# A change to a kernel

A Trainium2 kernel in raw Bass. Each change is traced through the code before it is run; then its result is given, and at the end why.

## The inputs

From the reference program:

~~~python
D_MODEL = 1024
BATCH = 1
SEQ = 2048
DEPTH = 1
DEC_BATCH = 8
DEC_SEQ = 8
PAST_LEN = 4096
PAGE_SIZE = 128
HEAD_DIM = 64
H_A = 4
H_B = 6
H_C = 6
D_A = H_A * HEAD_DIM
D_B = H_B * HEAD_DIM
D_C = H_C * HEAD_DIM
D_MIX = D_A + D_B + D_C
D_FF = 4 * D_MODEL
DILATIONS = ((128, 1), (512, 4), (2048, 16))
MAX_WINDOW = 2048
BLK = 128
MLSTM_CHUNK = 128
RMS_EPS = 1e-6
SB_BIAS_INIT = -8.0
PROJ_SIZES = (D_A, D_A, D_A, D_A, H_A, H_A, D_B, D_B, D_B, D_C, D_C, D_C)
PROJ_COLS = sum(PROJ_SIZES)
kernel_name = 'hymba_mlstm_dilated_stickbreaking_step'
_drawn_inputs = setup_inputs
def setup_inputs(seed: int = 0) -> dict:
    key = jax.random.key(seed)
    ks = jax.random.split(key, 24)
    nrm = jax.random.normal
    n_pages = PAST_LEN // PAGE_SIZE
    n_phys = (DEC_BATCH * n_pages * 5) // 4
    wb = min(MAX_WINDOW, PAST_LEN)
    page_table = jax.random.permutation(ks[9], n_phys)[:DEC_BATCH * n_pages]
    page_table = page_table.reshape(DEC_BATCH, n_pages).astype(jnp.int32)
    return {
        'x_prompt': nrm(ks[0], (BATCH, SEQ, D_MODEL), jnp.float32),
        'x_sample': nrm(ks[1], (DEC_BATCH, DEC_SEQ, D_MODEL), jnp.float32),
        'state_mlstm_c': 0.1 * nrm(ks[2], (DEPTH, DEC_BATCH, H_A, HEAD_DIM, HEAD_DIM), jnp.float32),
        'state_mlstm_n': 0.5 * nrm(ks[3], (DEPTH, DEC_BATCH, H_A, HEAD_DIM), jnp.float32),
        'state_mlstm_m': 0.5 * nrm(ks[4], (DEPTH, DEC_BATCH, H_A), jnp.float32),
        'cache_win_k': nrm(ks[5], (DEPTH, DEC_BATCH, wb, H_B, HEAD_DIM), jnp.float32),
        'cache_win_v': nrm(ks[6], (DEPTH, DEC_BATCH, wb, H_B, HEAD_DIM), jnp.float32),
        'cache_sb_k': nrm(ks[7], (DEPTH, n_phys, PAGE_SIZE, H_C, HEAD_DIM), jnp.float32),
        'cache_sb_v': nrm(ks[8], (DEPTH, n_phys, PAGE_SIZE, H_C, HEAD_DIM), jnp.float32),
        'page_table': page_table,
        'w_in': nrm(ks[10], (DEPTH, D_MODEL, PROJ_COLS), jnp.float32) * D_MODEL ** -0.5,
        'b_igate': 0.1 * nrm(ks[11], (DEPTH, H_A), jnp.float32),
        'b_fgate': 3.0 + 0.1 * nrm(ks[12], (DEPTH, H_A), jnp.float32),
        'b_sb': SB_BIAS_INIT + 0.1 * nrm(ks[21], (DEPTH, H_C), jnp.float32),
        'g_mlstm': 1.0 + 0.05 * nrm(ks[13], (DEPTH, D_A), jnp.float32),
        'w_out': nrm(ks[14], (DEPTH, D_MIX, D_MODEL), jnp.float32) * D_MIX ** -0.5,
        'g_pre_mix': 1.0 + 0.05 * nrm(ks[15], (DEPTH, D_MODEL), jnp.float32),
        'g_post_mix': 1.0 + 0.05 * nrm(ks[16], (DEPTH, D_MODEL), jnp.float32),
        'g_pre_mlp': 1.0 + 0.05 * nrm(ks[17], (DEPTH, D_MODEL), jnp.float32),
        'g_post_mlp': 1.0 + 0.05 * nrm(ks[18], (DEPTH, D_MODEL), jnp.float32),
        'w_up': nrm(ks[19], (DEPTH, D_MODEL, D_FF), jnp.float32) * D_MODEL ** -0.5,
        'w_down': nrm(ks[20], (DEPTH, D_FF, D_MODEL), jnp.float32) * D_FF ** -0.5,
    }
def setup_inputs(seed=0):
    import zlib
    import numpy as np
    out = dict(_drawn_inputs(seed))
    spreads = {}
    factors = {'b_sb': 8.0}
    for name, (base, spread) in spreads.items():
        noise = np.random.default_rng([zlib.crc32(name.encode()), seed]).standard_normal(out[name].shape)
        drawn = base * np.exp(spread * noise) if base else spread * noise
        out[name] = __import__('jax').numpy.asarray(drawn.astype(out[name].dtype))
    for name, factor in factors.items():
        out[name] = (out[name] * factor).astype(out[name].dtype)
    return out
~~~

## The kernel

This version passes the check below. Parts that the changes do not touch are left out, as marked.

~~~python
from contextlib import ExitStack
import concourse.bass as bass
from concourse import mybir
F32 = mybir.dt.float32
F32R = mybir.dt.float32r
I32 = mybir.dt.int32
ALU = mybir.AluOpType
ACT = mybir.ActivationFunctionType
AX = mybir.AxisListType
P = 128
D = 1024
KD = D // P
# ... lines 13 to 15 left out
SEQ = 2048
NT = SEQ // P
# ... lines 18 to 23 left out
PAGES, PAGE = 32, 128
# ... lines 25 to 46 left out
    def sb(self, name, shape, dt=F32):
        return self.ctx.enter_context(self.nc.sbuf_tensor(f"{self.phase}_{name}", shape, dt))
    def at(self, name, shape, place, dt=F32):
        n = 4
        for x in shape[1:]:
            n *= x
        tile = self.nc.alloc_sbuf_tensor_at(f"{self.phase}_{name}", shape, dt, offset=place[0])
        place[0] += -(-n // 32) * 32
        assert place[0] <= place[1]
        return tile
    def ps(self, name, shape):
        return self.ctx.enter_context(self.nc.psum_tensor(f"{self.phase}_{name}", shape, F32))
    def sem(self, name):
        self.sems.append(self.nc.alloc_semaphore(f"{self.phase}_{name}"))
        return self.sems[-1]
# ... lines 62 to 72 left out
def project_phase(nc, A, S, O, F):
    TILES = NT + 1
    WIDE = 3 * NC
    with ExitStack() as ctx:
        m = Mem(nc, ctx, "p1")
        WH, WL, first_free = [None, None], [None, None], []
# ... lines 79 to 83 left out
        WS = [m.sb(f"WS{i}", [P, WIDE]) for i in range(2)]
# ... lines 85 to 93 left out
        PT = [m.sb(f"PT{i}", [P, WIDE]) for i in range(2)]
# ... lines 95 to 192 left out
        h_out = [m.sem(f"h_out{i}") for i in range(3)]
# ... lines 194 to 210 left out
        RAW = PT + WS
# ... lines 212 to 314 left out
        def _(sp):
# ... lines 316 to 322 left out
            def tokens(t):
                if t >= 2:
                    sp.wait_ge(ss_ok, t - 1)
                if t < NT:
                    sp.dma_start(X[t % 2][:, :], A["x_prompt"][t * P:(t + 1) * P, :]).then_inc(x_in[t % 2], 16)
                    return
                for half in range(2):
                    sp.dma_start(X[t % 2][half * NS:(half + 1) * NS, :], A["x_sample"][:, :]).then_inc(x_in[t % 2], 16)
# ... lines 331 to 451 left out
        def _(act):
# ... lines 453 to 460 left out
            def high(t):
                act.wait_ge(turned, t + 1)
                if t >= 3:
                    act.wait_ge(mm_ok, 3 * (t - 2))
                    act.wait_ge(h_out[t % 3], 32 * (t // 3))
                for h in range(2):
                    ins = act.activation(HH[t % 3][:, 4 * h:4 * h + 4, :], HP[:, h, :].rearrange("p (k t) -> p k t", k=4), ACT.Copy)
                ins.then_inc(hi_ok, 1)
                if t == 0:
                    for k in range(2, KD):
                        scaled(k)
                act.activation(X[t % 2][:, :], X[t % 2][:, :], ACT.Square, accum_out=ss[:, t:t + 1]).then_inc(ss_ok, 1)
                act.wait_ge(ss_ok, t + 1)
                act.activation(ms[:, t:t + 1], ss[:, t:t + 1], ACT.Sqrt, scale=1.0 / D, bias=eps[:, :]).then_inc(ms_ok, 1)
# ... lines 475 to 547 left out
        def _(dve):
# ... lines 549 to 559 left out
            def low(t):
# ... lines 561 to 880 left out
class FirstPair:
    CH = 512
# ... lines 883 to 885 left out
        self.first = self.last - 8 * SEQ - 32
# ... lines 887 to 890 left out
    def load(self, eng, S, q):
        cols = slice(q * self.CH, (q + 1) * self.CH)
        eng.dma_start(self.Q[:, cols], S["qkT"][GC, :, cols]).then_inc(self.first_in[q], 16)
        eng.dma_start(self.K[:, cols], S["qkT"][GC + 3, :, cols]).then_inc(self.first_in[q], 16)
class FirstHead:
# ... lines 896 to 902 left out
    def load(self, eng, S):
        for dst, src in ((self.Q, S["qkT"][GB]), (self.K, S["qkT"][GB + 3])):
            for a in range(2):
                eng.dma_start(dst[a * HD:(a + 1) * HD, :], src[0:HD, 0:SEQ]).then_inc(self.qk_in, 16)
def stick_prompt_phase(nc, A, S, O, F, H):
    CH, QT_ = 512, 4
# ... lines 909 to 928 left out
    with ExitStack() as ctx:
# ... lines 930 to 937 left out
        T = [m.sb(f"T{i}", [P, CH]) for i in range(NT_)]
        m.sb("apart", [P, (F.last - nc.sbuf_base + 3) // 4])
# ... lines 940 to 997 left out
        def _(sp):
            def store(n):
                g, c = divmod(n, SEQ // CH)
                sp.wait_ge(y_ok, n + 1)
                sp.dma_start(S["yT"][g + 5:g + 6, :, c * CH:(c + 1) * CH].rearrange("a p t -> p (a t)"), YS[n % 2][:, :]).then_inc(y_out[n % 2], 16)
            def load(g):
                i = g % 2
                if g >= 2:
                    sp.wait_ge(av_ok, opening[4 * (g - 1)])
                sp.dma_start(Q[i][:, :], S["qkT"][g + GC:g + GC + 1, :, 0:SEQ].rearrange("a p t -> p (a t)")).then_inc(qkv_in[i], 16)
                sp.dma_start(K[i][:, :], S["qkT"][g + GC + 3:g + GC + 4, :, 0:SEQ].rearrange("a p t -> p (a t)")).then_inc(qkv_in[i], 16)
                sp.dma_start(V[i][:, :, :], O["p_sv"][:, g * P:(g + 1) * P].rearrange("(b p) n -> p b n", p=P)).then_inc(qkv_in[i], 16)
# ... lines 1010 to 1020 left out
        def _(act):
# ... lines 1022 to 1034 left out
            def evict(v, h):
# ... lines 1036 to 1039 left out
                act.activation(T[(2 * v + h) % NT_][:, a:CH], TP[h][:, a:CH], ACT.Copy).then_inc(ta_ok, 1)
# ... lines 1041 to 1057 left out
        def _(dve):
# ... lines 1059 to 1081 left out
            def evict(v, h):
# ... lines 1083 to 1086 left out
                dve.tensor_copy(T[(2 * v + h) % NT_][:, a:CH], TP[h][:, a:CH]).then_inc(tv_ok, 1)
# ... lines 1088 to 1146 left out
def dilated_prompt_phase(nc, A, S, O, T, H):
# ... lines 1148 to 1161 left out
    def tokens(x, b, u, first, n):
        if b == 0:
            return x[:, (u + first) * P:(u + first + n) * P]
        if b == 1:
            lo = (u // 4 + first) * P
            return x.rearrange("p (m f) -> p f m", f=4)[:, u % 4, lo:lo + n * P]
        return x.rearrange("p (m f) -> p f m", f=16)[:, u, :]
    def pieces(b, u):
# ... lines 1170 to 1185 left out
    with ExitStack() as ctx:
# ... lines 1187 to 1256 left out
        def _(sp):
            def load_qk(h):
# ... lines 1259 to 1261 left out
                for dst, src in ((Q[i], S["qkT"][GB + g]), (K[i], S["qkT"][GB + 3 + g])):
                    for a in range(2):
                        sp.dma_start(dst[a * HD:(a + 1) * HD, :], src[d, 0:SEQ]).then_inc(qk_in[i], 16)
# ... lines 1265 to 1297 left out
            for i in range(2):
                sp.wait_ge(H.y_out[i], 16 * 6)
# ... lines 1300 to 1361 left out
        def _(act):
# ... lines 1363 to 1376 left out
            def high(h, i):
                c = slice(i * 512, (i + 1) * 512)
                if h == 0 and i == 0:
                    act.wait_ge(H.qk_in, 64)
                elif i == 0:
                    act.wait_ge(qk_in[h % 3], 64 * (h // 3 + (h % 3 > 0)))
                    if h >= 2:
                        act.wait_ge(sa_ok, upto(h - 2, CY - 1))
                act.activation(QH[h % 2][:, c], Q[h % 3][:, c], ACT.Copy)
                act.activation(KH[h % 2][:, c], K[h % 3][:, c], ACT.Copy).then_inc(h_ok, 1)
# ... lines 1387 to 1545 left out
class SampleState:
# ... lines 1547 to 1550 left out
        self.first = place[0]
# ... lines 1552 to 1568 left out
    def load(self, eng, A, S):
        eng.dma_start(self.X[:, :], S["nat"][SEQ:SEQ + NS, KA:QB]).then_inc(self.loaded, 16)
        eng.dma_start(self.QT[:, :, :], S["qkT"][0:2, :, SEQ:SEQ + NS].rearrange("g p t -> p g t")).then_inc(self.loaded, 16)
        for h in range(2):
            half = slice(h * HD, (h + 1) * HD)
            eng.dma_start(self.KZ[half, h, :, :], S["qkT"][2:4, half, SEQ:SEQ + NS].rearrange("g p t -> p g t")).then_inc(self.loaded, 16)
        eng.dma_start(self.bias[:, 0:HA], row_bcast(A["b_igate"], NS)).then_inc(self.loaded, 16)
        eng.dma_start(self.bias[:, HA:2 * HA], row_bcast(A["b_fgate"], NS)).then_inc(self.loaded, 16)
        eng.dma_start(self.C0[0:HD, :, :, :], A["state_c"].rearrange("b h e d -> e b h d")).then_inc(self.loaded, 16)
        eng.dma_start(self.C0[HD:HD + 1, :, :, :], A["state_n"].rearrange("(a b) h d -> a b h d", a=1)).then_inc(self.loaded, 16)
        eng.dma_start(self.gm[:, :, :].rearrange("p h e -> p (h e)"), row_bcast(A["g_mlstm"], NS)).then_inc(self.loaded, 16)
        for q in range(DB):
            eng.dma_start(self.mr[q * DT:(q + 1) * DT, :], A["state_m"][q:q + 1, :].broadcast_to([DT, HA])).then_inc(self.loaded, 16)
# ... lines 1582 to 1622 left out
class CachedWindow:
# ... lines 1624 to 1641 left out
        self.first = nc.sbuf_base + 4 * DB * PAGES + 2 * 4 * PagedCache.NP * NC
# ... lines 1643 to 1662 left out
    def load(self, eng, b, dst, src, landed):
        i, seq = b % self.NK, src[b, :, :]
        far = seq[0:1536, :].rearrange("(n r) c -> n r c", r=16)[:, 0:8, :]
        eng.dma_start(dst[i][:, 0:4, :], far[0:64].rearrange("n (a j) c -> n a (j c)", a=2)).then_inc(landed[i], 16)
        eng.dma_start(dst[i][:, 4:6, :], far[64:96].rearrange("n (a j) c -> n a (j c)", a=4)).then_inc(landed[i], 16)
        eng.dma_start(dst[i][:, 6:self.TL, :], seq[1536:WIN, :].rearrange("(p j) c -> p j c", j=4)).then_inc(landed[i], 16)
# ... lines 1669 to 1678 left out
        m.sb("apart", [P, (W.end - nc.sbuf_base + 3) // 4])
# ... lines 1680 to 1918 left out
class PagedCache:
    NP, NG, EARLY = 8, 4, 4
# ... lines 1921 to 1933 left out
    def load(self, eng, dst, src, landed, pages, q):
        for r in range(self.NP):
            eng.dma_start(dst[q][:, r, :], src[bass.ds(pages[self.NP - 1 - r], 1), :, :].rearrange("a p c -> p (a c)")).then_inc(landed[q], 16)
# ... lines 1937 to 1951 left out
def dilated_sample_phase(nc, A, S, O, W, G):
    PAIRS, HT_, TL, HW = 3, 2 * DT, W.TL, 32
# ... lines 1954 to 1959 left out
    with ExitStack() as ctx:
# ... lines 1961 to 1963 left out
        m.sb("apart", [P, (W.end - nc.sbuf_base + 3) // 4])
# ... lines 1965 to 1968 left out
        PT = [m.sb(f"PT{i}", [P, TL + 1, R]) for i in range(2)]
# ... lines 1970 to 1988 left out
        def _(pool):
            pool.wait_ge(G.t_in, 16)
            for i, q in enumerate((3, 0, 1, 2)):
                pages = G.pages_of(mybir.EngineType.Pool, 0, q)
                pool.wait_ge(ok["av"], DB - G.EARLY + i + 1)
                G.load(pool, G.V, A["cache_sb_v"], G.v_in, pages, q)
        @block.sync
        def _(sp):
# ... lines 1997 to 2002 left out
            for i, q in enumerate((3, 0, 1, 2)):
                pages = G.pages_of(mybir.EngineType.SP, 0, q)
                sp.wait_ge(ok["kt_ps"], (DB - G.EARLY + i + 1) * NBANK)
# ... lines 2006 to 2180 left out
def stick_sample_phase(nc, A, S, O, W, G, E):
    NP, PAIRS, HT_ = G.NP, 3, 2 * DT
    NG, C = PAGES // NP, PAIRS * HT_
# ... lines 2184 to 2186 left out
    with ExitStack() as ctx:
# ... lines 2188 to 2199 left out
        EE = m.sb("E", [P, NP, C])
        L = [m.sb(f"L{i}", [P, NP, C]) for i in range(2)]
        SL = [m.sb(f"SL{i}", [P, NP + 1, C]) for i in range(2)]
        AR = m.sb("AR", [P, NP, C])
        T = [m.sb(f"T{i}", [P, NP, PAIRS, HW]) for i in range(2)]
        SI = m.sb("SI", [P, DB, C])
# ... lines 2206 to 2351 left out
        def _(dve):
# ... lines 2353 to 2396 left out
            dve.tensor_copy(BB[:, 1:NP, :], BB[:, 0:1, :].broadcast_to([P, NP - 1, C])).then_inc(bb_ok, 1)
# ... lines 2398 to 2413 left out
            for n in range(N):
# ... lines 2415 to 2428 left out
                src = SI[:, b, :] if q == 0 else SL[1 - s][:, NP, :]
                dve.tensor_copy(SL[s][:, 0, :], src).then_inc(s_ok, 1)
# ... lines 2431 to 2451 left out
        def _(pe):
# ... lines 2453 to 2546 left out
            values(N - 1)
# ... lines 2548 to 2554 stand in the diff
        self.mem = m = Mem(nc, ctx, "fc", kept=True)
        H, low, top = self.H, -(-nc.sbuf_base // 32) * 32, nc.sbuf_usable_end // 32 * 32
        self.TH, self.TL = [None] * 4, [None] * 4
        self.first = top - 8 * 7 * 4 * H
        split = [self.first, top]
        for kk in (3, 2, 1, 0):
            self.TL[kk] = m.at(f"TL{kk}", [P, 7, H], split, F32R)
            self.TH[kk] = m.at(f"TH{kk}", [P, 7, H], split, F32R)
# ... lines 2563 to 2570 stand in the diff
        self.raw_in, self.tt_ok, self.th_ok, self.tl_ok = (m.sem(x) for x in ("raw_in", "tt_ok", "th_ok", "tl_ok"))
        self.ahead = top - 12 * D
        early = [self.ahead, top]
        later = [low, low + 20 * D]
# ... lines 2575 to 2578 left out
        self.w_in = [m.sem(f"w_in{i}") for i in range(6)]
    def tokens(self, eng, S, t):
# ... lines 2581 to 2601 stand in the diff
        pool.tensor_tensor(C[1][:, :], b[3], C[0][:, :], ALU.subtract).then_inc(self.tt_ok, 1)
        pool.tensor_tensor(C[2][:, :], b[3], b[1], ALU.subtract).then_inc(self.tt_ok, 1)
        pool.wait_ge(self.tt_ok, 4 * kk + 2)
        pool.tensor_tensor(C[3][:, :], b[2], C[1][:, :], ALU.subtract).then_inc(self.tt_ok, 1)
    def high(self, act, kk):
# ... lines 2607 to 2630 stand in the diff
        ident = m.sb("ident", [P, P])
        Y = [m.sb("Y", [P, KD, P]), E.Y[1]]
        YH = [m.sb(f"YH{i}", [P, KD, P], F32R) for i in range(2)]
        YL = [m.sb(f"YL{i}", [P, KD, P], F32R) for i in range(2)]
        X = [m.sb(f"X{i}", [P, D]) for i in range(2)]
        X1 = [m.sb(f"X1{i}", [P, D]) for i in range(2)]
# ... lines 2637 to 2642 stand in the diff
        HP = m.ps("HP", [P, 2, 512])
        w_in = E.w_in + [m.sem(f"w_in{i}") for i in range(6, KD)]
# ... lines 2645 to 2651 left out
        yl_ok = m.sem("yl_ok")
# ... lines 2653 to 2661 left out
        x1_out, h_out = E.x1_out, E.h_out
        block = ctx.enter_context(nc.Block(no_gpsimd_drain=True))
        TILES = NT + 1
# ... lines 2665 to 2667 left out
        def _(sp):
            def load_w(k):
                sp.dma_start(W[k][:, :], A["w_out"][k * P:(k + 1) * P, :]).then_inc(w_in[k], 16)
            def load(t):
                s, cols = t % 2, slice(t * P, t * P + P)
                if t >= 2:
                    sp.wait_ge(yl_ok, t - 1)
                if t == NT:
                    sp.wait_ge(E.s_out, 32)
                sp.dma_start(Y[s][:, :, :], S["yT"][:, :, cols].rearrange("g p t -> p g t")).then_inc(y_in[s], 16)
# ... lines 2678 to 2693 left out
            for t in range(TILES):
                s = t % 2
                if t + 2 < TILES:
                    load(t + 2)
                    load_x(t + 2)
                sp.wait_ge(x1_ok, t + 1)
                sp.dma_start(S["x1"][t * P:t * P + P, :], X1[s][:, :]).then_inc(x1_out[s], 16)
                sp.wait_ge(h_ok, t + 1)
                sp.dma_start(S["hT"][:, :, t * P:t * P + P].rearrange("g p t -> p g t"), H[s][:, :, :]).then_inc(h_out[s], 16)
                if t == 6:
                    sp.wait_ge(wl_ok, 2 * KD)
                    sp.wait_ge(E.s_out, 32)
                    for i in range(2):
# ... lines 2707 to 2712 stand in the diff
        @block.gpsimd
        def _(pool):
            def high(t):
                s = t % 2
                if t == 0:
                    pool.wait_ge(E.y_in[0], 16)
                else:
                    pool.wait_ge(y_in[s], 16 * ((t + 1) // 2))
                if t >= 2:
                    pool.wait_ge(z_ok, t - 1)
                pool.tensor_copy(YH[s][:, :, :], y_tile(t)[:, :, :]).then_inc(yh_ok, 1)
            for t in range(TILES):
                high(t)
                if t == 0:
                    pool.memset(eps[:, :], EPS).then_inc(consts, 1)
                    pool.memset(ident[:, :], 0.0).then_inc(consts, 1)
                    pool.wait_ge(consts, 2)
                    pool.affine_select(out=ident[:, :], in_=ident[:, :], compare_op=ALU.not_equal, fill=1.0, base=0,
# ... lines 2731 to 2736 stand in the diff
                cols = slice(half * 512, half * 512 + 512)
                for k in range(KD):
# ... lines 2739 to 2741 left out
            for t in range(TILES):
                s = t % 2
                act.wait_ge(z_ok, t + 1)
                if t >= 2:
                    act.wait_ge(turned, t - 1)
# ... lines 2747 to 2752 stand in the diff
                act.activation(st[s][:, 4:5], st[s][:, 3:4], ACT.Sqrt, scale=1.0 / D, bias=eps[:, :]).then_inc(root_ok, 1)
                if t in (8, 11, 14):
                    E.high(act, (t - 8) // 3)
        @block.vector
        def _(dve):
            def low(t):
                s = t % 2
                dve.wait_ge(yh_ok, t + 1)
                dve.tensor_tensor(YL[s][:, :, :], y_tile(t)[:, :, :], YH[s][:, :, :].bitcast(F32), ALU.subtract).then_inc(yl_ok, 1)
            for half in range(2):
                cols = slice(half * 512, half * 512 + 512)
                for k in range(KD):
                    if half == 0 and k == 1:
                        low(0)
                    dve.wait_ge(wh_ok, half * KD + k + 1)
                    dve.tensor_tensor(WL[:, k, cols], W[k][:, cols], WH[:, k, cols].bitcast(F32), ALU.subtract).then_inc(wl_ok, 1)
            low(1)
            dve.wait_ge(g_in, 32)
            for t in range(TILES):
# ... lines 2772 to 2775 left out
                if t >= 2:
                    dve.wait_ge(x1_out[s], 16 * (t // 2))
# ... lines 2778 to 2780 left out
                dve.wait_ge(x_in[s], 16 * (t // 2 + 1) + (16 if t == NT else 0))
# ... lines 2782 to 2787 stand in the diff
                dve.tensor_scalar(XN[s][:, :], X1[s][:, :], st[s][:, 5:6], None, ALU.mult).then_inc(xn_ok, 1)
                if t in (8, 11, 14):
# ... lines 2790 to 2795 stand in the diff
                for h in range(2):
                    ins = dve.tensor_tensor(H[s][:, 4 * h:4 * h + 4, :], HP[:, h, :].rearrange("p (k t) -> p k t", k=4),
# ... lines 2798 to 2800 left out
        def _(pe):
            def project(t):
                s = t % 2
                pe.wait_ge(yl_ok, t + 1)
                if t >= 2:
                    pe.wait_ge(v_ok, t - 1)
                for h in range(2):
                    cols = slice(h * 512, h * 512 + 512)
                    for k in range(KD):
# ... lines 2810 to 2812 left out
                        pe.matmul(Z[s][:, h, :], YH[s][:, k, :], WL[:, k, cols], start=False, stop=False)
# ... lines 2814 to 2830 left out
def mlp_phase(nc, A, S, O, E):
    CH, H = 704, 352
    NCH = (SEQ + NS) // CH
    TILES = NT + 1
    PAIRS, GRP = KF // 2, 2
    NG = PAIRS // GRP
    RW, RB, AHEAD = 4, 3, 3
# ... lines 2838 to 2841 left out
    SUMS = ("S1", "S3", "S2", "S4")
    def prepared(c, kk):
        return 7 * (4 * c + kk - E.EARLY if c else kk - E.EARLY)
# ... lines 2845 to 2878 left out
    with ExitStack() as ctx:
# ... lines 2880 to 2882 left out
        m.sb("apart", [P, (E.low + 16 * D - nc.sbuf_base + 3) // 4])
# ... lines 2884 to 2886 left out
        RAW = [m.sb(f"RAW{i}", [P, 4, H]) for i in range(2)]
        SC = m.sb("SC", [P, 4, 4, P])
        WD = [m.sb(f"WD{i}", [P, 4, P]) for i in range(RB)]
        WH = [m.sb(f"WH{i}", [P, 4, P], F32R) for i in range(RW)]
        WL = [m.sb(f"WL{i}", [P, 4, P], F32R) for i in range(RW)]
        UH = [m.sb(f"UH{i}", [P, 2, CH], F32R) for i in range(3)]
        UL = [m.sb(f"UL{i}", [P, 2, CH], F32R) for i in range(3)]
        V = m.sb("V", [P, H])
        C = [m.sb(f"C{i}", [P, H]) for i in range(4)]
        acc = m.sb("acc", [P, KD, CH])
        st = [m.sb(f"st{i}", [P, 3]) for i in range(2)]
        assert nc.sbuf_base <= E.first
        UP = [m.ps(f"UP{i}", [P, 2, 512]) for i in range(2)]
        DP = [m.ps(f"DP{i}", [P, 2, 512]) for i in range(2)]
# ... lines 2901 to 2907 stand in the diff
        tt_ok = m.sem("tt_ok")
        th_ok = m.sem("th_ok")
        tl_ok = m.sem("tl_ok")
# ... lines 2911 to 2933 left out
        def up_bank(i):
            return UP[i // 2][:, i % 2, 0:H]
        def down_bank(i):
            return DP[i % 4 // 2][:, i % 2, 0:H]
# ... lines 2938 to 2945 stand in the diff
                return RAW[0][:, :, :].rearrange("p a n -> p (a n)")[:, 0:D]
# ... lines 2947 to 2949 left out
        def work_tile(c, q):
            return RAW[1 - q % 2 if c == NCH - 1 else 1][:, :, :].rearrange("p a n -> p (a n)")[:, 0:D]
        def added_by_pool(c, q):
            return c == NCH - 1 and q % 2 == 0
        def added(eng, c, q):
# ... lines 2955 to 2957 left out
                eng.wait_ge(y_ok, c * TQ + (q + 1) // 2)
# ... lines 2959 to 2968 stand in the diff
                return WD[down_block(c, x, i) % RB][:, :, :]
# ... lines 2970 to 2974 left out
        def weight_ready(eng, w):
# ... lines 2976 to 2979 left out
            elif LHS[i][0] == "S":
                eng.wait_ge(sc_ok, 4 * pair(c, x) + SUMS.index(LHS[i]) + 1)
# ... lines 2982 to 2987 left out
        def _(sp):
# ... lines 2989 to 2995 left out
            def down(d):
# ... lines 2997 to 3000 left out
                    sp.wait_ge(wl_ok, number["D", c0, r0 // KD, r0 % KD] + 1)
# ... lines 3002 to 3011 stand in the diff
                sp.dma_start(x_tile(c, q)[0:rows, :], S["x1"][c * CH + q * P:c * CH + q * P + rows, :]).then_inc(x_in, 16)
# ... lines 3013 to 3020 stand in the diff
                if kind == "U" and x == 0 and c:
                    sp.wait_ge(tl_ok, prepared(c + 1, 0))
                    load_x(c - 1, 0)
                for i in range(7 if kind == "U" else KD):
                    if kind == "D":
# ... lines 3026 to 3028 left out
                        if x == NG - 1 and c + 1 < NCH and i in (2, 4):
                            kk = i // 2 + 1
                            sp.wait_ge(tl_ok, prepared(c + 1, kk - 1))
                            load_h(c + 1, kk, raw_in[kk % 2])
# ... lines 3033 to 3041 left out
                if kind == "U" and x == 10 and c == 0:
                    for s in range(2):
                        sp.wait_ge(E.x1_out[s], 16 * (TILES // 2 + (s < TILES % 2)))
                        sp.wait_ge(E.h_out[s], 16 * (TILES // 2 + (s < TILES % 2)))
# ... lines 3046 to 3057 left out
        def _(pool):
# ... lines 3059 to 3063 left out
            def tokens(c, kk):
                n, t = prepared(c, kk), prepared(c, kk) // 7 * 4
                pieces_in(pool, c, kk)
                b = [piece(c, kk, j) for j in range(4)]
                last = None
                for e, (out, x, y) in enumerate(((C[0], b[1], b[0]), (C[1], b[3], C[0][:, :]), (C[2], b[3], b[1]), (C[3], b[2], C[1][:, :]))):
                    if c and kk:
                        pool.wait_ge(tl_ok, n - 7 + e + 1)
                    elif c and e == 0:
                        pool.wait_ge(ul_ok, 4 * c * PAIRS)
                    if e == 1:
                        pool.wait_ge(tt_ok, t + 1)
# ... lines 3076 to 3083 stand in the diff
                        tokens(c + 1, kk)
            pool.wait_ge(x_in, 16 * NCH * TQ)
# ... lines 3086 to 3091 left out
        def _(act):
            act.dma_start(g_post[:, :], row_bcast(A["g_post_mlp"], P)).then_inc(g_in, 16)
            def move(i):
                b, j = divmod(i, 8)
                rows = (WIN - DT) // 8
                for dst, src in (("s_wk", "cache_win_k"), ("s_wv", "cache_win_v")):
                    to = O[dst][b:b + 1, j * rows:(j + 1) * rows, :].rearrange("b (a w) c -> (b a) (w c)", w=5)
                    of = A[src][b:b + 1, j * rows + DT:(j + 1) * rows + DT, :].rearrange("b (a w) c -> (b a) (w c)", w=5)
                    act.dma_start(to, of).then_inc(moved, 16)
            def high(w):
                if w >= len(units):
                    return
                if w >= RW:
                    act.wait_ge(mm_ok, w - RW + 1)
                weight_ready(act, w)
                act.activation(WH[w % RW][:, :, :], weight_block(w), ACT.Copy).then_inc(wh_ok, 1)
            def tokens(c, kk, e):
                name = operands(c)[e]
                if c:
                    act.wait_ge(mm_ok, number["U", c - 1, PAIRS - 1, 6] + 1)
                if name[0] == "T":
                    i = int(name[1])
                    act.wait_ge(tt_ok, prepared(c, kk) // 7 * 4 + i)
                    src = C[i - 1][:, :]
                else:
                    pieces_in(act, c, kk)
                    src = piece(c, kk, {"B11": 0, "B21": 2, "B22": 3}[name])
                act.activation(TH[kk][:, RHS.index(name), :], src, ACT.Copy).then_inc(th_ok, 1)
            def hidden(c, p, k):
# ... lines 3121 to 3138 left out
                act.activation(UH[u % 3][:, f, n * H:(n + 1) * H], t, ACT.Copy).then_inc(uh_ok, 1)
# ... lines 3140 to 3144 left out
            def first_sum(c, g, j, n):
                i = ((c * NG + g) * KD + j) * 2 + n
                if n == 0:
# ... lines 3148 to 3156 stand in the diff
                t, rows = c * TQ + q, rows_of(c, q)
                act.wait_ge(turned, t + 1)
# ... lines 3159 to 3166 left out
                    act.wait_ge(consts, 3)
                act.activation(st[t % 2][0:rows, 1:2], st[t % 2][0:rows, 0:1], ACT.Sqrt, scale=1.0 / D,
# ... lines 3169 to 3177 stand in the diff
                    w = number[kind, c, x, i]
                    high(w + AHEAD)
# ... lines 3180 to 3192 left out
                    else:
                        if x == NG - 1 and c + 1 < NCH:
                            for e in range(4) if i % 2 == 0 else range(4, 7):
                                tokens(c + 1, i // 2, e)
# ... lines 3197 to 3211 left out
        def _(dve):
            def sums(c, p, names):
                u = pair(c, p)
                raw = WU[u % 2]
                a = {f"A{j + 1}{k + 1}": raw[:, 4 * k:4 * k + 4, j * P:(j + 1) * P] for j in range(2) for k in range(2)}
                s = lambda i: SC[:, i - 1, :, :]
                dve.wait_ge(wu_in[u % 2], 16 * (u // 2 + 1))
                for name, x, y, op in (("S1", a["A21"], a["A22"], ALU.add), ("S3", a["A11"], a["A21"], ALU.subtract),
                                       ("S2", s(1), a["A11"], ALU.subtract), ("S4", a["A12"], s(2), ALU.subtract)):
                    if name not in names:
                        continue
                    if u:
                        dve.wait_ge(wl_ok, block(*divmod(u - 1, PAIRS), name) + 1)
                    if name == "S2":
                        dve.wait_ge(sc_ok, 4 * u + 1)
                    if name == "S4":
                        dve.wait_ge(sc_ok, 4 * u + 3)
                    dve.tensor_tensor(s(int(name[1])), x, y, op).then_inc(sc_ok, 1)
            def low(w):
# ... lines 3231 to 3233 left out
                dve.tensor_tensor(WL[w % RW][:, :, :], weight_block(w), WH[w % RW][:, :, :].bitcast(F32), ALU.subtract).then_inc(wl_ok, 1)
            def tokens(c, kk, e):
                name = operands(c)[e]
                dve.wait_ge(th_ok, prepared(c, kk) + e + 1)
                src = C[int(name[1]) - 1][:, :] if name[0] == "T" else piece(c, kk, {"B11": 0, "B21": 2, "B22": 3}[name])
                j = RHS.index(name)
                dve.tensor_tensor(TL[kk][:, j, :], src, TH[kk][:, j, :].bitcast(F32), ALU.subtract).then_inc(tl_ok, 1)
            def hidden(c, p, k):
# ... lines 3242 to 3245 left out
                dve.tensor_tensor(UL[u % 3][:, f, cols], C[2 * f + n][:, :], UH[u % 3][:, f, cols].bitcast(F32), ALU.subtract).then_inc(ul_ok, 1)
            def combine(c, p, i):
# ... lines 3248 to 3252 left out
                if i == 2:
                    dve.wait_ge(v_ok, 2 * u + 1)
                    dve.tensor_tensor(C[3][:, :], up_bank(2), V[:, :], ALU.add).then_inc(v_ok, 1)
                if i == 3:
                    dve.wait_ge(v_ok, 2 * u + 2)
                    dve.tensor_tensor(C[3][:, :], up_bank(3), C[3][:, :], ALU.add).then_inc(c_ok, 1)
                if i == 5:
                    dve.tensor_tensor(C[2][:, :], up_bank(2), V[:, :], ALU.add).then_inc(c_ok, 1)
                if i == 6:
                    dve.tensor_tensor(C[1][:, :], up_bank(3), V[:, :], ALU.add).then_inc(c_ok, 1)
            def later_sum(c, g, j, n):
# ... lines 3264 to 3269 left out
                a = acc[:, j, n * H:(n + 1) * H]
# ... lines 3271 to 3283 left out
                dve.tensor_tensor(x[0:rows, :], y[0:rows, :], x[0:rows, :], ALU.add).then_inc(y_ok, 1)
            low(0)
# ... lines 3286 to 3296 stand in the diff
                for i in range(7 if kind == "U" else KD):
                    w = number[kind, c, x, i]
                    low(w + AHEAD)
# ... lines 3300 to 3303 left out
                    if kind == "U":
                        if i in (2, 3, 4) and pair(c, x) + 1 < NCH * PAIRS:
                            sums(*divmod(pair(c, x) + 1, PAIRS), (SUMS[:2], SUMS[2:3], SUMS[3:])[i - 2])
# ... lines 3307 to 3325 left out
        def _(pe):
# ... lines 3327 to 3330 left out
            def up(c, p, i):
# ... lines 3332 to 3347 left out
                for kk in range(4):
                    if p == 0 and (c or kk >= E.EARLY):
                        pe.wait_ge(tl_ok, prepared(c, kk) + operands(c).index(RHS[i]) + 1)
# ... lines 3351 to 3392 left out
def build(nc, A, O):
    S = {name: nc.dram_tensor(f"scratch_{name}", shape, F32).ap() for name, shape in (
        ("nat", (TP, NATC)),
        ("xh", (NT + 1, P, D)),
        ("xl", (NT + 1, P, D)),
        ("qkT", (GROUPS, P, TP)),
        ("bm", (HB, 3, SEQ)),
# ... lines 3400 to 3403 left out
    with ExitStack() as whole:
        E = FirstChunk(nc, whole)
        with ExitStack() as ctx:
            F = FirstPair(nc, ctx)
            H = FirstHead(nc, whole)
            project_phase(nc, A, S, O, F)
            stick_prompt_phase(nc, A, S, O, F, H)
        with ExitStack() as ctx:
            with ExitStack() as inner:
                T = SampleState(nc, inner)
# ... lines 3414 to 3439 left out
def kernel(**inputs):
# ... lines 3441 to 3450 left out
    for name, shape, _ in _OUTS:
        O[name] = nc.dram_tensor(f"out_{name}", shape, F32, kind="ExternalOutput").ap()
# ... lines 3453 to 3455 left out
~~~

## The check

Each version is built for the chip and then run in the instruction-level simulator with its race detector on. The run must end, and the outputs must be finite and agree with the reference within bounds. A version can fail by a data race, a semaphore race, a deadlock, NaN or inf, wrong values, a read of memory that it has not written, or a refusal by the build. The simulator fills memory that was never written with NaN and refuses most reads of bytes that still belong to an earlier tile.

## Change 1, to the kernel above

~~~diff
--- before.py
+++ after.py
@@ -2548,7 +2548,7 @@
             pe.wait_ge(ar_ok, N)
             fold_out(DB - 1)
 class FirstChunk:
-    CH, H, EARLY = 704, 352, 3
+    CH, H, EARLY = 704, 352, 4
     RHS = ("B11", "T2", "T3", "T1", "B21", "T4", "B22")
     PREP = ("T1", "T2", "T3", "T4", "B11", "B21", "B22")
     def __init__(self, nc, ctx):
@@ -2563,8 +2563,11 @@
         self.low = low
         weights, pieces = [low, low + 16 * D], [low, low + 16 * D]
         self.WU = [m.at(f"WU{i}", [P, KD, 2 * P], weights) for i in range(2)]
-        self.RAW = m.at("RAW", [P, 4, H], pieces)
-        self.C = [m.at(f"C{i}", [P, H], pieces) for i in range(4)]
+        self.middle = low + 20 * D + 24 * H
+        behind, under = [low + 20 * D, self.middle], [low + 16 * D, low + 20 * D]
+        self.RAW = [m.at("RAW", [P, 4, H], pieces), m.at("RAW3", [P, 4, H], behind)]
+        self.C = [[m.at(f"C{i}", [P, H], pieces) for i in range(4)],
+                  [m.at(f"D{i}", [P, H], under if i < 2 else behind) for i in range(4)]]
         self.wu_in = [m.sem(f"wu_in{i}") for i in range(2)]
         self.x1_out = [m.sem(f"x1_out{i}") for i in range(2)]
         self.h_out = [m.sem(f"h_out{i}") for i in range(2)]
@@ -2581,21 +2584,21 @@
         eng.dma_start(self.Y[t][:, :, :], S["yT"][:, :, t * P:(t + 1) * P].rearrange("g p t -> p g t")).then_inc(self.y_in[t], 16)
     def weight(self, eng, A, k):
         eng.dma_start(self.W[k][:, :], A["w_out"][k * P:(k + 1) * P, :]).then_inc(self.w_in[k], 16)
-    def whole(self, name):
-        return self.RAW[:, {"B11": 0, "B21": 2, "B22": 3}[name], :]
+    def whole(self, kk, name):
+        return self.RAW[kk // 3][:, {"B11": 0, "B21": 2, "B22": 3}[name], :]
     def load(self, eng, S, kk):
-        if kk:
+        if kk in (1, 2):
             eng.wait_ge(self.tl_ok, 7 * kk)
         for half in range(2):
-            to = self.RAW[:, 2 * half:2 * half + 2, :].rearrange("p a n -> p (a n)")
+            to = self.RAW[kk // 3][:, 2 * half:2 * half + 2, :].rearrange("p a n -> p (a n)")
             eng.dma_start(to, S["hT"][kk + 4 * half:kk + 4 * half + 1, :, 0:self.CH].rearrange("a p t -> p (a t)")).then_inc(self.raw_in, 16)
     def weights(self, eng, A, u):
-        eng.wait_ge(self.tl_ok, 7 * self.EARLY)
+        eng.wait_ge(self.tl_ok, 7 * 3)
         eng.dma_start(self.WU[u][:, :, :], A["w_up"][:, 2 * u * P:(2 * u + 2) * P].rearrange("(k p) n -> p k n", p=P)).then_inc(self.wu_in[u], 16)
     def differences(self, pool, kk):
-        b, C = [self.RAW[:, j, :] for j in range(4)], self.C
+        b, C = [self.RAW[kk // 3][:, j, :] for j in range(4)], self.C[kk // 3]
         pool.wait_ge(self.raw_in, 32 * (kk + 1))
-        if kk:
+        if kk in (1, 2):
             pool.wait_ge(self.tl_ok, 7 * kk)
         pool.tensor_tensor(C[0][:, :], b[1], b[0], ALU.subtract).then_inc(self.tt_ok, 1)
         pool.wait_ge(self.tt_ok, 4 * kk + 1)
@@ -2607,24 +2610,23 @@
         for e, name in enumerate(self.PREP):
             if e < 4:
                 act.wait_ge(self.tt_ok, 4 * kk + e + 1)
-            src = self.C[e][:, :] if e < 4 else self.whole(name)
+            src = self.C[kk // 3][e][:, :] if e < 4 else self.whole(kk, name)
             act.activation(self.TH[kk][:, self.RHS.index(name), :], src, ACT.Copy).then_inc(self.th_ok, 1)
     def low_part(self, dve, kk, es):
         for e in es:
             name = self.PREP[e]
             j = self.RHS.index(name)
             dve.wait_ge(self.th_ok, 7 * kk + e + 1)
-            src = self.C[e][:, :] if e < 4 else self.whole(name)
+            src = self.C[kk // 3][e][:, :] if e < 4 else self.whole(kk, name)
             dve.tensor_tensor(self.TL[kk][:, j, :], src, self.TH[kk][:, j, :].bitcast(F32), ALU.subtract).then_inc(self.tl_ok, 1)
 def mix_out_phase(nc, A, S, O, E):
     with ExitStack() as ctx:
         m = Mem(nc, ctx, "p3")
         assert nc.sbuf_base <= E.low
         m.sb("level", [P, (E.low - nc.sbuf_base + 3) // 4 or 1])
-        m.sb("apart", [P, (E.low + 20 * D - nc.sbuf_base + 3) // 4])
+        m.sb("apart", [P, (E.middle - nc.sbuf_base + 3) // 4])
         W = E.W[:]
         WH = m.sb("WH", [P, KD, D], F32R)
-        WL = m.sb("WL", [P, KD, D], F32R)
         g_post = m.sb("g_post", [P, D])
         g_mlp = m.sb("g_mlp", [P, KD])
         eps = m.sb("eps", [P, 1])
@@ -2637,6 +2639,8 @@
         XN = [m.sb(f"XN{i}", [P, D]) for i in range(2)]
         H = [m.sb(f"H{i}", [P, KD, P]) for i in range(2)]
         st = [m.sb(f"st{i}", [P, 6]) for i in range(2)]
+        assert nc.sbuf_base <= E.first
+        WL = m.sb("WL", [P, KD, D], F32R)
         assert nc.sbuf_base <= E.first + 8 * 7 * E.H
         W += [m.sb(f"W{i}", [P, D]) for i in range(6, KD)]
         Z = [m.ps(f"Z{i}", [P, 2, 512]) for i in range(2)]
@@ -2707,6 +2711,8 @@
                         sp.wait_ge(h_out[i], 16 * 3)
                 if t in (6, 9, 12):
                     E.load(sp, S, (t - 6) // 3)
+                if t == 13:
+                    E.load(sp, S, 3)
                 if t == 15:
                     for u in range(2):
                         E.weights(sp, A, u)
@@ -2731,6 +2737,9 @@
                                        pattern=[[-1, P]], channel_multiplier=1).then_inc(consts, 1)
                 if t in (10, 13, 16):
                     E.differences(pool, (t - 10) // 3)
+                if t == 16:
+                    pool.wait_ge(yl_ok, 16)
+                    E.differences(pool, 3)
         @block.scalar
         def _(act):
             for half in range(2):
@@ -2747,6 +2756,8 @@
                 act.activation(XN[s][:, :], Z[s][:, :, :].rearrange("p a b -> p (a b)"), ACT.Square, accum_out=st[s][:, 0:1]).then_inc(sq_ok, 1)
                 act.wait_ge(sq_ok, 2 * t + 1)
                 act.activation(st[s][:, 1:2], st[s][:, 0:1], ACT.Sqrt, scale=1.0 / D, bias=eps[:, :]).then_inc(root_ok, 1)
+                if t == NT:
+                    E.high(act, 3)
                 act.wait_ge(x1_ok, t + 1)
                 act.activation(XN[s][:, :], X1[s][:, :], ACT.Square, accum_out=st[s][:, 3:4]).then_inc(sq_ok, 1)
                 act.wait_ge(sq_ok, 2 * t + 2)
@@ -2782,6 +2793,8 @@
                 dve.tensor_tensor(X1[s][:, :], X1[s][:, :], X[s][:, :], ALU.add).then_inc(x1_ok, 1)
                 if t + 2 < TILES:
                     low(t + 2)
+                if t == NT:
+                    E.low_part(dve, 3, range(3))
                 dve.wait_ge(root_ok, 2 * t + 2)
                 dve.reciprocal(st[s][:, 5:6], st[s][:, 4:5]).then_inc(rec_ok, 1)
                 dve.wait_ge(rec_ok, 2 * t + 2)
@@ -2790,6 +2803,8 @@
                     E.low_part(dve, (t - 8) // 3, range(4))
                 if t in (9, 12, 15):
                     E.low_part(dve, (t - 9) // 3, range(4, 7))
+                if t == NT:
+                    E.low_part(dve, 3, range(3, 7))
                 dve.wait_ge(turned, t + 1)
                 if t >= 2:
                     dve.wait_ge(h_out[s], 16 * (t // 2))
@@ -2901,7 +2916,6 @@
         consts = m.sem("consts")
         moved = m.sem("moved")
         wd_in = [m.sem(f"wd_in{i}") for i in range(RB)]
-        h0_in = m.sem("h0_in")
         raw_in = [m.sem(f"raw_in{i}") for i in range(2)]
         x_in = m.sem("x_in")
         g_in = m.sem("g_in")
@@ -2938,8 +2952,6 @@
         def turned_tile(c, q):
             return DP[q % 2] if c < NCH - 1 or q % 4 < 2 else UP[q % 2]
         def piece(c, kk, b):
-            if c == 0:
-                return acc[:, kk + 4 * (b // 2), b % 2 * H:(b % 2 + 1) * H]
             return RAW[kk % 2][:, b, :]
         def x_tile(c, q):
             if c < NCH - 1:
@@ -2959,10 +2971,11 @@
             else:
                 eng.wait_ge(y_ok, c * TQ + q + 1)
         def pieces_in(eng, c, kk):
-            if c == 0:
-                eng.wait_ge(h0_in, 32)
-            else:
-                eng.wait_ge(raw_in[kk % 2], 32 * (2 * (c - 1) + kk // 2 + 1))
+            eng.wait_ge(raw_in[kk % 2], 32 * (2 * (c - 1) + kk // 2 + 1))
+        def mixed_out(eng):
+            for s in range(2):
+                eng.wait_ge(E.x1_out[s], 16 * (TILES // 2 + (s < TILES % 2)))
+                eng.wait_ge(E.h_out[s], 16 * (TILES // 2 + (s < TILES % 2)))
         def weight_block(w):
             kind, c, x, i = units[w]
             if kind == "D":
@@ -3002,10 +3015,7 @@
                 sp.dma_start(WD[d % RB][:, :, :], A["w_down"][4 * g * P:(4 * g + 4) * P, j * P:(j + 1) * P].rearrange("(f p) n -> p f n", p=P)).then_inc(wd_in[d % RB], 16)
             def load_h(c, kk, landed):
                 for half in range(2):
-                    if c == 0:
-                        to = acc[:, kk + 4 * half, :]
-                    else:
-                        to = RAW[kk % 2][:, 2 * half:2 * half + 2, :].rearrange("p a n -> p (a n)")
+                    to = RAW[kk % 2][:, 2 * half:2 * half + 2, :].rearrange("p a n -> p (a n)")
                     sp.dma_start(to, S["hT"][kk + 4 * half:kk + 4 * half + 1, :, c * CH:(c + 1) * CH].rearrange("a p t -> p (a t)")).then_inc(landed, 16)
             def load_x(c, q):
                 rows = rows_of(c, q)
@@ -3013,8 +3023,6 @@
             def store(c, q):
                 added(sp, c, q)
                 sp.dma_start(target(c, q), x_tile(c, q)[0:rows_of(c, q), :]).then_inc(y_out, 16)
-            for kk in range(E.EARLY, 4):
-                load_h(0, kk, h0_in)
             for d in range(RB):
                 down(d)
             for kind, c, x in segs:
@@ -3076,8 +3084,6 @@
                     if e == 3:
                         pool.wait_ge(tt_ok, t + 2)
                     pool.tensor_tensor(out[:, :], x, y, ALU.subtract).then_inc(tt_ok, 1)
-            for kk in range(E.EARLY, 4):
-                tokens(0, kk)
             for kind, c, x in segs:
                 if kind == "D" and x == NG - 1 and c + 1 < NCH:
                     for kk in range(4):
@@ -3148,9 +3154,7 @@
                     act.wait_ge(dn_ok, i // 2 + 1)
                 else:
                     act.wait_ge(mm_ok, number["D", c, g, j] + 1)
-                if c == 0:
-                    act.wait_ge(tl_ok, prepared(1, 0))
-                else:
+                if c:
                     act.wait_ge(turned, c * TQ)
                 act.activation(acc[:, j, n * H:(n + 1) * H], down_bank(i), ACT.Copy).then_inc(ev_a, 1)
             def square(c, q):
@@ -3169,9 +3173,7 @@
                                bias=eps[0:rows, :]).then_inc(root_ok, 1)
             for w in range(AHEAD):
                 high(w)
-            for e in range(7):
-                for kk in range(E.EARLY, 4):
-                    tokens(0, kk, e)
+            mixed_out(act)
             moves, before = 0, None
             for kind, c, x in segs:
                 for i in range(7 if kind == "U" else KD):
@@ -3286,11 +3288,8 @@
             sums(0, 0, SUMS[:3])
             for w in range(1, AHEAD):
                 low(w)
-            for e in range(7):
-                for kk in range(E.EARLY, 4):
-                    tokens(0, kk, e)
-                if e == 3:
-                    sums(0, 0, SUMS[3:])
+            mixed_out(dve)
+            sums(0, 0, SUMS[3:])
             dve.wait_ge(g_in, 16)
             before = None
             for kind, c, x in segs:
~~~

### Trace

1. Hunks in order.
 - `EARLY` goes 3→4.
 - `FirstChunk` gets `middle`, a second set of pieces `RAW3` and `D0..D3`, and `RAW`/`C` become lists.
 - `whole`, `load`, `differences`, `high` and `low_part` index by `kk // 3`. The `tl_ok` waits stay only for `kk in (1, 2)`; `weights` waits for `7 * 3`.
 - `mix_out_phase` moves "apart" to `E.middle` and places `WL` after `st`, with a new assert.
 - SP adds `E.load(sp, S, 3)` at t=13. Pool adds a `yl_ok` wait and `differences(pool, 3)` at t=16. ACT adds `high(act, 3)` at t=16. DVE adds two `low_part` calls at t=16.
 - `mlp_phase` drops `h0_in` and the chunk-0 piece loads, differences, copies and subtractions, adds `mixed_out` for ACT and DVE, and drops the `tl_ok` wait in `first_sum`.

2. Placement of the new pieces. `RAW` is 4·352·4 = 5632 bytes and each `C` is 1408. `behind` is 24·352 = 8448 bytes: `RAW3` 5632 plus `D2`, `D3` 2816, exactly full. `under` is 4096 bytes and takes `D0`, `D1` (2816). All sizes are multiples of 32, so the asserts in `at` hold. `weights` fills `low` to `low+16D` with two 8192-byte `WU`; it meets `RAW` and `C[0]` only, so `7 * 3` covers every piece it overwrites.

3. Space in `mix_out_phase`, from `low`: `middle` 28928; `WH` → 61696; `g_post` → 65792; `g_mlp`, `eps` → 65856 with padding; `ident` → 66368; `Y`, `YH`, `YL` → 86848; `X`, `X1`, `XN`, `H` → 119616; `st` → 119680. The first assert needs top−low ≥ 119680 + 78848 = 198528. `WL` ends at 152448, and the second needs 152448 + 78848 − 19712 = 211584. The Trainium skill gives about 208 KiB usable, 212992 bytes, leaving 1408 for whatever lies beneath `low`. Tight, but it appears to fit; the exact base is not printed.

4. Does `WL` collide with `TH3`/`TL3`? Slot kk=3 occupies `first` to `first+19712`, and `WL` may reach into it. `E.high(act, 3)` writes there at t=16, after `act.wait_ge(z_ok, t + 1)`, which is 17: the last projection has finished with `WL`. DVE's `TL3` follows `th_ok`. The new assert keeps `H`, `X1` and `st` below `first`.

5. Who owns `under` at t=16? The allocation lines 2575 to 2578 are left out, but 20D of `later` holds five 4096-byte tiles, and the fifth may be `E.Y[1]` or a `W`. `pool.wait_ge(yl_ok, 16)` means `low(15)` has run, the last reader of an odd `Y`; tile 16 uses slot 0. Weights were finished by `wl_ok` 16 at t=6. Either occupant is free before `D0` is written.

6. Does anything stall at t=16? Pool reaches `differences(2)`, which needs `tl_ok` 14 from DVE's t=12; then `yl_ok` 16, issued by DVE at t=13; then `raw_in` 128 from SP's t=13. ACT waits `tt_ok` 13..16, DVE waits `th_ok` 22..28. At t=16 DVE issues `x1_ok` before `low_part(3)`, and ACT runs `high(3)` before it waits `x1_ok`. No cycle appears. `C[1]` is fresh, so dropping the `tl_ok` wait for kk=3 costs no overwrite.

7. Data for load 3: columns 0:704 of `hT` need tiles 0..5. At t=6 SP waits for `h_out[i]` 48 on both slots, which covers them; t=13 is later on the same queue.

8. How is `raw_in` counted now? Each load gives two DMAs, `.then_inc(self.raw_in, 16)`, 32 per kk. Pool waits `32 * (kk + 1)`: 32, 64, 96, 128. In the old scheme load 1 first waits `tl_ok` 7 and load 2 waits `tl_ok` 14. Those increments follow Pool's earlier `differences`, so the previous count has been consumed before new increments start.

9. The new trip: SP at t=12 issues load 2 (counts 64→96). At t=13 it waits `x1_ok` 14 and `h_ok` 14, then issues load 3 under `if t == 13:`. `load` has `if kk in (1, 2):`, so kk=3 has no wait. Does `h_ok` 14 imply load 2 landed? `differences(2)` is Pool's t=16 work, after `high(16)`. `high(16)` waits on `y_in[0]` from `load(16)`, which SP issues at t=14, after load 3. So nothing has waited on `raw_in` 96 when load 3 starts, and Pool's wait always comes after load 3 was issued.

10. By this count alone, `raw_in` ≥ 96 could be met by 16 from one half of load 2 plus 16 from one half of load 3, or by partial engine counts of all four. The Trainium skill's DMA page says completion is not FIFO per issuing engine, and that two DMAs in flight sharing one semaphore let a wait pass before the earlier one has landed. Issuing both from SP is no order. `differences(2)` would then read `RAW[0]` with load 2 unfinished. Is there another wait between? Pool's `tl_ok` 14 concerns kk=1, and ACT's and DVE's reads of kk=2 rely on `tt_ok` alone. Neither of these closes it.

11. Contrast with `h_out`: at t=6 the store of tile 6 is issued before `sp.wait_ge(h_out[i], 16 * 3)`, which looks alike. But DVE waited `h_out[0]` ≥ 48 before writing `H[0]` for tile 6, so the count was already reached. That pattern is closed; `raw_in` has no wait of its own for 96 before load 3.

12. `mlp_phase`. The pieces for c=0 vanish, and `prepared(1, 0)` is now 0, so its own `tt_ok`, `th_ok`, `tl_ok` start at chunk 1. `X1` and `H` of the mix phase lie near offsets 95040..119616, over `UL`, `V`, `C` and `acc`; `mixed_out` on ACT and DVE waits for those stores before `hidden`, `combine` and `first_sum`. Pool writes `C` only after `ul_ok`, behind DVE. `WH`, `WL`, `SC` and `WD`, written earlier, sit lower, over tiles without a pending store.

13. Forecast. The likely fault is the `raw_in` wait for 96, if the increments of loads 2 and 3 are unordered between themselves; it would then exist on every schedule, since load 3 is always issued before that wait. It should be reported as a wait that different increments can meet, with the possible stale read of `RAW[0]` as its consequence. The tight `WL` space is the lesser risk.

Verdict before the run: it fails with a semaphore race (chance of passing: 13 in 100).

### Result

The version passed the check. It also gave the right result on a Trainium2 chip.

## Why change 1 passed

A near version failed with a data race:

~~~text
RaceCondition: Single-core race (core 0)
WRITE(p4_V) without proper synchronization with prior op READ(p3_X10) that updates fc_x1_out0 to 144, but this WRITE only waited on fc_x1_out0 >= 128. The prior op is SDMA packets on HWDGE queue of SP (qSPDynamicHW) engines 0,1,2,3,4,5,6,7,8,9,10,11,12,13,14,15 (#915 on engine 0).
Prior Instruction I-26220 :  SP DMACopy wait:S[p3_x1_ok]>=17 out=[dt.float32@scratch_x1_set+2097152:[[1024, 128], [1, 1024]]] in=[dt.float32@p3_X10_set:[[1024, 128], [1, 1024]]] queue=qSPDynamicHW mode=Copy oob_is_err=True cce_op=AluOpType.bypass single_packet=False ant_dge_precooked=True  update:S[fc_x1_out0]+=16
[cut]
~~~

From that version to this one (the hunks that bear on the fault; 5 others are left out):

~~~diff
--- before.py
+++ after.py
@@ -2975,8 +2972,9 @@
                 eng.wait_ge(y_ok, c * TQ + q + 1)
         def pieces_in(eng, c, kk):
-            if c == 0:
-                eng.wait_ge(h0_in, 32)
-            else:
-                eng.wait_ge(raw_in[kk % 2], 32 * (2 * (c - 1) + kk // 2 + 1))
+            eng.wait_ge(raw_in[kk % 2], 32 * (2 * (c - 1) + kk // 2 + 1))
+        def mixed_out(eng):
+            for s in range(2):
+                eng.wait_ge(E.x1_out[s], 16 * (TILES // 2 + (s < TILES % 2)))
+                eng.wait_ge(E.h_out[s], 16 * (TILES // 2 + (s < TILES % 2)))
         def weight_block(w):
             kind, c, x, i = units[w]
@@ -3183,7 +3174,5 @@
             for w in range(AHEAD):
                 high(w)
-            for e in range(7):
-                for kk in range(E.EARLY, 4):
-                    tokens(0, kk, e)
+            mixed_out(act)
             moves, before = 0, None
             for kind, c, x in segs:
@@ -3300,9 +3289,6 @@
             for w in range(1, AHEAD):
                 low(w)
-            for e in range(7):
-                for kk in range(E.EARLY, 4):
-                    tokens(0, kk, e)
-                if e == 3:
-                    sums(0, 0, SUMS[3:])
+            mixed_out(dve)
+            sums(0, 0, SUMS[3:])
             dve.wait_ge(g_in, 16)
             before = None
~~~

The place where the near version broke is the new overlap between phases. "apart" now ends at `E.middle` and `WL` sits above `st`, so by the trace's offsets `X1` starts at `low` + 95040. The printed `mlp_phase` tiles put `V` at about `low` + 96800, so it lands on `X1[0]`. That tile's last store may still be reading when the next phase starts.

`mixed_out` keeps this right. With `TILES` = 17 it waits for 16·(8+1) = 144 on slot 0 and 128 on slot 1, for both `x1_out` and `h_out`. It stands on ACT and on DVE before their loops over `segs`.

The near version lacks `mixed_out`. Its message names a write of `p4_V` against the store reading `p3_X10`: that store brings `fc_x1_out0` to 144, while the write had waited only for 128. The added calls supply the missing 16. The rule is in the code and the message: a compute engine's write over a tile must be ordered after its last store, here by a wait for that store's full count.

The forecast fault, `raw_in` ≥ 96, drew no report. The message gives a DMA one definite value ("to 144"), which does not show why. The Trainium skill's DMA page says that completion is not FIFO per issuing engine; one correct chip run does not settle it.

The trace in hindsight. Steps 10 and 13 went wrong as a forecast. They did not weigh that Pool's `high(16)` has waited for the full count of `load(16)`, which SP issues after load 3, and expected `pool.wait_ge(self.raw_in, 32 * (kk + 1))` to be reported. That the checker flags two same-queue DMAs sharing a semaphore was never checked.

The code facts in steps 8 and 9 recount correctly: load 2 ends at 96, load 3 at 128, nothing waits for 96 before load 3 is issued, and the passing version still has this.

Step 12 reached the place that the near version broke, and named `mixed_out` as its guard, but gave it one sentence without the counts 144 and 128. Step 3's tight sum is settled by the build.

To carry over. When a change moves one phase's tiles under the next phase's, recount every wait on the last stores per slot (an odd tile count gives one slot an extra 16). Where two DMAs in flight on one queue share a semaphore, keep the hazard from the skill page in mind, but first look for a wait on the full count of a later DMA on the same queue and engines: by that page each engine's increment lands after its earlier writes.
